# A change to a kernel

A Trainium2 kernel in Tile. Each change is traced through the code before it is run; then its result is given, and at the end why.

## The inputs

From the reference program:

~~~python
D_MODEL = 1024
BATCH = 1
SEQ = 512
DEPTH = 2
D_PLE = 256
D_LRU = 3 * D_MODEL // 4
D_RET = 3 * D_MODEL // 4
D_SGU = D_MODEL // 2
D_MIX = D_LRU + D_RET + D_SGU
LRU_BLOCKS = 8
LRU_BLOCK_DIM = D_LRU // LRU_BLOCKS
CONV_WIDTH = 4
LRU_C = 8.0
RET_HEADS = 6
RET_HEAD_DIM = D_RET // RET_HEADS
RET_CHUNK = 128
ROPE_BASE = 10000.0
SGU_GROUPS = 4
SGU_GROUP_DIM = D_SGU // SGU_GROUPS
SGU_CHUNK = 128
D_IN = 2 * D_LRU + 4 * D_RET + 3 * D_SGU
EPS = 1e-6
kernel_name = "hymba_lru_retention_sgu_trunk"
_first_inputs = setup_inputs
_narrow_inputs = setup_inputs
~~~

The reference program's inputs, by name, type and shape:

~~~text
x: float32 [1, 512, 1024]
p: float32 [2, 1, 512, 256]
positions: int32 [1, 512]
mix_norm: float32 [2, 1024]
w_in: float32 [2, 1024, 6144]
lru_conv_w: float32 [2, 4, 768]
lru_conv_b: float32 [2, 768]
lru_w_a: float32 [2, 8, 96, 96]
lru_b_a: float32 [2, 768]
lru_w_x: float32 [2, 8, 96, 96]
lru_b_x: float32 [2, 768]
lru_lambda: float32 [2, 768]
ret_norm: float32 [2, 768]
sgu_ln_g: float32 [2, 512]
sgu_ln_b: float32 [2, 512]
sgu_w_s: float32 [2, 4, 128, 128]
sgu_b_s: float32 [2, 4, 128]
w_out: float32 [2, 2048, 1024]
ple_norm: float32 [2, 1024]
w_ple_gate: float32 [2, 1024, 1024]
w_ple_proj: float32 [2, 256, 1024]
final_norm: float32 [1024]
~~~

## The kernel

This version passes the check below. Parts that the changes do not touch are left out, as marked.

~~~python
from collections import deque
from contextlib import ExitStack
import numpy as np
import concourse.bass as bass
import concourse.tile as tile
from concourse import mybir
from concourse._compat import with_exitstack
F32 = mybir.dt.float32
F32R = mybir.dt.float32r
I32 = mybir.dt.int32
AF = mybir.ActivationFunctionType
ALU = mybir.AluOpType
P = 128
DM, S, DEPTH = 1024, 512, 2
KD = DM // P
NH, DH = 6, 128
D_LRU, D_RET, D_SGU = 768, 768, 512
RET_DECAY = 1.0 - 2.0 ** (-5.0 - np.arange(6))
CHUNK_DECAY = [float(x) for x in RET_DECAY**128]
# ... lines 20 to 27 stand in the diff
V_LG, V_LB, NVEC = 160, 168, 176
LOOK = 4
WARM = 11
def plan():
# ... lines 32 to 48 stand in the diff
            out += [(l, "oret", f, 768), (l, "oret", f + 1, 768), (l, "olru", f, 768), (l, "olru", f + 1, 768)]
        out += [(l, "p", 0, 1024)]
        for f in range(8):
            out += [(l, "gate", P * f, 1024)]
# ... lines 53 to 63 stand in the diff
def trunk(ctx, tc, a):
    nc = tc.nc
    cp = ctx.enter_context(tc.tile_pool(name="cp", bufs=1))
    wp = ctx.enter_context(tc.tile_pool(name="wp", bufs=4))
    tp = ctx.enter_context(tc.tile_pool(name="tp", bufs=2))
    ps = ctx.enter_context(tc.tile_pool(name="ps", bufs=4, space=bass.MemoryType.PSUM))
# ... lines 70 to 97 stand in the diff
                SC.copy(x[k][0], r[:, S * k : S * k + S])
                V.tensor_sub(x[k][1], r[:, S * k : S * k + S], f32(x[k][0]))
            ready[i] = x
        else:
            hi = wp.tile([P, 1024], F32R, tag="whi", name=f"whi{i}")
            lo = wp.tile([P, 1024], F32R, tag="wlo", name=f"wlo{i}")
            m = rows(chunks[i])
            for c in halves(i, n):
                if i < 2:
                    V.tensor_copy(hi[:m, c], r[:m, c])
                else:
                    SC.copy(hi[:m, c], r[:m, c])
                V.tensor_sub(lo[:m, c], r[:m, c], f32(hi[:m, c]))
            ready[i] = (hi, lo)
# ... lines 112 to 118 stand in the diff
        i = st["use"]
        assert chunks[i][:3] == (l, kind, idx), (chunks[i], l, kind, idx)
        prefetch(i + 1)
        st["use"] += 1
        return ready.pop(i)
    bg = deque()
    side = []
    def step(pe, evict=None, look=LOOK, n_bg=3, pre=None):
        prefetch(st["use"] + look)
        pe()
        for e in side:
            e[0] -= 1
        while side and side[0][0] <= 0:
            side.pop(0)[1]()
        for _ in range(min(n_bg, len(bg))):
            bg.popleft()()
        if pre:
            pre()
        if evict:
            evict()
    def drain():
        while bg:
            bg.popleft()()
    def mm3(out, wh, wl, xh, xl, first, last):
        T.matmul(out, wh, xh, start=first, stop=False)
        T.matmul(out, wh, xl, start=False, stop=False)
        T.matmul(out, wl, xh, start=False, stop=last)
    def bank(tag="mm", bufs=4, shape=(P, S), name="acc"):
        return ps.tile(list(shape), F32, tag=tag, name=name, bufs=bufs)
    cst = cp.tile([P, 4], F32, name="cst")
    V.memset(cst[:, 0:1], float(np.float32(np.pi / 2)))
    V.memset(cst[:, 1:2], 1e-34)
    SC.activation(cst[:, 2:3], cst[:, 0:1], AF.Square)
    vec = cp.tile([P, NVEC], F32, name="vec")
    nc.scalar.dma_start(out=vec, in_=a["vecs"])
    hT = cp.tile([P, KD, S], F32, name="hT")
    for d in range(KD):
# ... lines 156 to 162 stand in the diff
    nc.sync.dma_start(out=ident, in_=a["ident"])
    inv = cp.tile([P, 2], F32, name="inv")
    nc.sync.dma_start(out=inv, in_=a["rope_c"])
    retc = cp.tile([P, 3 * NH], F32, name="retc")
    nc.sync.dma_start(out=retc, in_=a["ret_c"])
    posi = tp.tile([P, S], I32, tag="m2", name="posi")
    nc.sync.dma_start(out=posi, in_=a["positions"].partition_broadcast(P))
    ones = cp.tile([P, P], F32, name="ones")
    V.memset(ones, 1.0)
    mask = cp.tile([P, P], F32, name="mask")
    G.affine_select(mask, ones, pattern=[[1, P]], compare_op=ALU.is_ge, fill=0.0, base=0, channel_multiplier=-1)
    onesr = cp.tile([P, P], F32R, name="onesr")
    V.tensor_copy(onesr, ones)
    warm = bank("o", 1, name="warm")
    for _ in range(WARM):
        T.matmul(warm[:, :P], ones, ones, start=True, stop=True)
    def ret_c(i, h):
        return retc[:, NH * i + h : NH * i + h + 1]
    def col(base, i):
        return vec[:, base + i : base + i + 1]
    def rsqrt(v, n):
# ... lines 184 to 186 left out
        for _ in range(3):
            V.tensor_mul(t, y, y)
            V.scalar_tensor_tensor(t, t, -0.5, v, op0=ALU.mult, op1=ALU.mult)
            V.scalar_tensor_tensor(y, t, 1.5, y, op0=ALU.add, op1=ALU.mult)
        return y
    nrm = {}
    def norm_tile(d, wbase, x):
        h = hT[:, d, :]
        if x is not None:
            SC.activation(x[d][0], h, AF.Copy, scale=col(wbase, d))
            V.scalar_tensor_tensor(x[d][1], h, col(wbase, d), f32(x[d][0]), op0=ALU.mult, op1=ALU.subtract)
        norm_square(d, slice(0, S))
    def norm_square(d, c):
        n = c.stop - c.start
# ... lines 201 to 207 stand in the diff
        else:
            if n < S and d == KD - 1:
                nrm["last"] = sq
            else:
                (V if d == KD - 1 else G).tensor_add(nrm["acc"][:, c], nrm["acc"][:, c], sq[:, :n])
    def norm_stat(t0=0, nt=4, diag=True):
        v = tp.tile([P, nt], F32, tag="nv", name="nv")
        if diag:
            pst = bank("st", 1, (P, 4), name="nst")
            for t in range(nt):
                T.matmul(pst[:, t : t + 1], nrm["acc"][:, P * (t0 + t) : P * (t0 + t) + P], ones[:, 0:1], start=True, stop=True)
            V.tensor_scalar(v, pst, 1.0 / DM, EPS, op0=ALU.mult, op1=ALU.add)
        else:
            pst = [bank(tag, 1, (P, 1), name="nst" + tag) for tag in ("st", "o")]
            for t in range(nt):
                T.matmul(pst[t], nrm["acc"][:, P * (t0 + t) : P * (t0 + t) + P], ones[:, 0:1], start=True, stop=False)
            for t in range(nt):
                T.matmul(pst[t], nrm["last"][:, P * t : P * t + P], ones[:, 0:1], start=False, stop=True)
            for t in range(nt):
                V.tensor_scalar(v[:, t : t + 1], pst[t], 1.0 / DM, EPS, op0=ALU.mult, op1=ALU.add)
        r = rsqrt(v, nt)
        if not diag:
            return r
        rh = tp.tile([P, 4], F32R, tag="rh", name="rh")
# ... lines 232 to 238 stand in the diff
        nrm["r"] = r
    def norm_bcast():
        R = bank("st", 1, name="nR")
        T.matmul(R, onesr, nrm["dg"][0], start=True, stop=False)
        T.matmul(R, onesr, nrm["dg"][1], start=False, stop=True)
        nrm["R"] = tp.tile([P, S], F32, tag="R", name="R", bufs=1)
        SC.copy(nrm["R"], R)
        rn = tp.tile([P, 8], F32, tag="rn", name="rn")
        V.tensor_copy(rn[:, 0:4], nrm["r"])
        V.tensor_mul(rn[:, 4:8], nrm["r"], nrm["r"])
        nrm["rn"] = rn
    def feat_steps(l, y, kinds, evicts, look=LOOK, n_bg=3, mid=None):
        accs = []
        def pe():
            ws = [take(l, *k) for k in kinds]
            for _ in kinds:
                accs.append(bank())
            for k in range(KD):
                for acc, (wh, wl) in zip(accs, ws):
                    mm3(acc, wh[:, P * k : P * k + P], wl[:, P * k : P * k + P], *y[k], k == 0, k == KD - 1)
            if mid:
                mid()
        step(pe, lambda: [e(acc) for e, acc in zip(evicts, accs)], look=look, n_bg=n_bg)
    def tok_steps(l, y, off, evict):
        ws = []
        for th in range(2):
            accs = []
            def pe():
                if not ws:
                    ws.extend([take(l, "inv", (off, 0)), take(l, "inv", (off, 1))])
                acc = bank(shape=(P, 2, 256))
                accs.append(acc)
                for j in range(2):
                    t = slice(P * (2 * th + j), P * (2 * th + j) + P)
                    for k in range(KD):
                        wh, wl = ws[k // 4]
                        c = slice(256 * (k % 4), 256 * (k % 4) + 256)
                        mm3(acc[:, j, :], y[k][0][:, t], y[k][1][:, t], wh[:, c], wl[:, c], k == 0, k == KD - 1)
            step(pe, lambda: evict(th, accs[0]), look=LOOK if th == 0 else LOOK - 2)
    def split_to(x, src, e=None):
        SC.copy(x[0], src)
        (e or V).tensor_sub(x[1], src, f32(x[0]))
    def silu_scaled(acc, name):
        x = tp.tile([P, S], F32, tag="sg", name=f"sx{name}", bufs=3)
        V.tensor_mul(x, acc, nrm["R"])
        g = tp.tile([P, S], F32, tag="sgm", name=f"sg{name}", bufs=1)
        SC.activation(g, x, AF.Sigmoid)
        V.tensor_mul(x, x, g)
        return x
    cosT = cp.tile([P, S], F32, name="cosT")
    sinT = cp.tile([P, S], F32, name="sinT")
    def parts(x, bits, n):
        out = []
        for _ in range(n):
            if x == 0.0:
                break
            e = np.floor(np.log2(x))
            q = 2.0 ** (e - bits + 1)
            h = np.floor(x / q) * q
            out.append(float(h))
            x -= h
# ... lines 300 to 307 stand in the diff
        tmp = cp.tile([P, S], F32, tag="qk", name="angt")
        p2 = float(np.float32(2 * np.pi))
        def red(n, c, out=ang, x=ang):
            return lambda: V.scalar_tensor_tensor(out, n, -c, x, op0=ALU.mult, op1=ALU.add)
        def first():
            V.tensor_copy(ang, posi)
            V.tensor_scalar(ang, ang, inv[:, 0:1], None, op0=ALU.mult)
        def rnd(n, m, x=ang):
            def f():
                V.tensor_scalar(n, x, float(1.0 / m), ROUND, op0=ALU.mult, op1=ALU.add)
                V.tensor_scalar(n, n, -ROUND, None, op0=ALU.add)
            return f
        def last():
# ... lines 321 to 331 left out
    def softplus():
        e, d, s, q = sp_tmp
        V.tensor_scalar(d, lam, -1.0, None, op0=ALU.mult)
        V.tensor_tensor(e, lam, d, op=ALU.max)
        SC.activation(e, e, AF.Exp, scale=-1.0)
        V.tensor_scalar(s, e, 2.0, None, op0=ALU.add)
# ... lines 338 to 345 left out
        V.tensor_scalar(d, d, 0.0, None, op0=ALU.max)
        V.scalar_tensor_tensor(d, e, 2.0, d, op0=ALU.mult, op1=ALU.add)
        V.tensor_scalar(sp4, d, 4.0, None, op0=ALU.mult)
        V.tensor_scalar(spm8, d, -8.0, None, op0=ALU.mult)
    y = act_tiles(SLOTS[0]["y"], "y0_")
    norm_tile(0, V_MIX, y)
    prefetch(1)
    for d in range(1, KD):
        norm_tile(d, V_MIX, y)
    def norm_finish():
        norm_stat()
# ... lines 357 to 363 stand in the diff
                b, r = divmod(at, LB)
                n = min(LB - r, P * c + P - at)
                yield b, r, at - P * c, n
# ... lines 367 to 373 stand in the diff
                for j in range(1, 4):
# ... lines 375 to 393 stand in the diff
        bt = cp.tile([P, 512], F32, tag="qt", name="bt")
# ... lines 395 to 411 stand in the diff
            vv = tp.tile([P, 4], F32, tag="nv", name="lnv")
            V.tensor_mul(vv, mv[:, :, 1], rn[:, 4:8])
# ... lines 414 to 422 stand in the diff
            for c in range(4):
                g = slice(P * c, P * c + P)
                V.scalar_tensor_tensor(bt[:, g], rs[:, g], col(V_LB, 4 * l + c), bs[:, g], op0=ALU.mult, op1=ALU.add)
        def lru_group(g):
            rts, Ts, sTs, wsg = {}, {}, {}, []
            grp = LRU_GROUPS[g]
            def gate_step(gate, b):
                accs = []
                def pe():
                    if not wsg:
                        wsg.extend(take(l, "lg", g))
                    acc = (bank("sc", 2) if gate else bank())[:LB]
                    accs.append(acc)
# ... lines 436 to 442 stand in the diff
                    else:
                        V.tensor_mul(U[:, b, :], U[:, b, :], t)
                step(pe, ev, look=LOOK if (gate == 0 and b == grp[0]) else LOOK - 1, n_bg=1)
            for b in grp:
                for gate in range(2):
# ... lines 448 to 460 stand in the diff
                    u, A = U[:, b, :], rts[b]
                    V.scalar_tensor_tensor(A, A, 1.0, Ts[b], op0=ALU.add, op1=ALU.mult)
                    V.tensor_scalar(A, A, -1.0, 1.0, op0=ALU.mult, op1=ALU.add)
                    V.scalar_tensor_tensor(Ts[b], A, 1.0, sTs[b], op0=ALU.add, op1=ALU.mult)
                    V.tensor_mul(u, u, Ts[b])
# ... lines 466 to 484 stand in the diff
                V.tensor_mul(m1, m1, nrm["R"])
                hold["m1"] = m1
            def u_ev(acc):
                hold["m2"] = tp.tile([P, S], F32, tag="m2", name=f"m2_{c}")
                V.tensor_mul(hold["m2"], hold["m1"], acc)
            def g_ev(acc):
                sg = silu_scaled(acc, f"s{c}")
                m2 = hold["m2"]
                def fin(c=c):
# ... lines 494 to 507 stand in the diff
                        acc = bank()
                        accs.append(acc)
                        for k in range(4):
                            c = slice(256 * k + P * j, 256 * k + P * j + P)
                            mm3(acc, wh[:, c], wl[:, c], *sm[k], k == 0, k == 3)
                def ev():
                    for j in range(2):
# ... lines 515 to 530 stand in the diff
                    t = cp.tile([P, S], F32, tag="qt", name=f"rt{nm}{h}")
                    o = cp.tile([P, S], F32, tag="q" + nm, name=f"{nm}{h}")
                    V.tensor_mul(t[0:64, :], acc[64:128, :], sinT[64:128, :])
                    V.tensor_mul(t[64:128, :], acc[0:64, :], sinT[0:64, :])
                    V.tensor_mul(o, acc, cosT)
                    V.tensor_add(o, o, t)
                    hd[nm] = o
                return f
            def g_ev(acc):
                hd["sg"] = silu_scaled(acc, f"r{h}")
            feat_steps(l, y, [("in", OFF["k"] + P * h)], [rope_ev("k")])
            feat_steps(l, y, [("in", OFF["q"] + P * h)], [rope_ev("q")])
            def scores(h=h, hd=hd):
                k, q = hd["k"], hd["q"]
                kf = tp.tile([P, 8], F32, tag="kf", name=f"kf{h}")
                V.tensor_scalar(kf[:, 0:4], rn[:, 4:8], ret_c(0, h), None, op0=ALU.mult)
# ... lines 547 to 554 stand in the diff
                    c = slice(P * n, P * n + P)
                    T.matmul(b[:, n, :], k[:, c], q[:, c], start=True, stop=True)
                for n in range(3):
                    SC.activation(kn[:, n, :], t[:, n, :], AF.Copy, scale=kf[:, 4 + n : 5 + n])
# ... lines 559 to 582 stand in the diff
                V.tensor_scalar(of[:, 0:4], rn[:, 0:4], ret_c(2, h), None, op0=ALU.mult)
                V.tensor_mul(of[:, 4:8], of[:, 0:4], of[:, 0:4])
                oq = cp.tile([P, 4, P], F32, tag="qt", name="oq")
                SC.activation(oq.rearrange("p a b -> p (a b)"), o, AF.Square)
                v = tp.tile([P, 4], F32, tag="nv", name="ov")
                V.reduce_sum(v, oq, axis=mybir.AxisListType.X)
                V.scalar_tensor_tensor(v, v, 1.0 / DH, of[:, 4:8], op0=ALU.mult, op1=ALU.mult)
                V.tensor_scalar(v, v, EPS, None, op0=ALU.add)
                r = rsqrt(v, 4)
                V.tensor_mul(r, r, of[:, 0:4])
                ob = tp.tile([P, S], F32, tag="sq", name="ob")
                for t in range(4):
                    SC.activation(ob[:, P * t : P * t + P], o[:, P * t : P * t + P], AF.Copy, scale=r[:, t : t + 1])
                hd["ob"] = ob
            def otr(h=h, hd=hd):
                oT = bank("o", 1, name="oT")
                for t in range(4):
                    c = slice(P * t, P * t + P)
                    T.transpose(oT[:, c], hd["ob"][:, c], ident)
                m = tp.tile([P, S], F32, tag="m2", name=f"rm{h}")
                V.scalar_tensor_tensor(m, oT, col(V_RN, l * 6 + h), hd["sg"], op0=ALU.mult, op1=ALU.mult)
                split_to(rm[h], m)
            feat_steps(l, y, [("in", OFF["gr"] + P * h)], [g_ev])
            side.extend([[1, scores], [2, states], [3, omm], [5, otr]])
# ... lines 607 to 613 stand in the diff
                sg = silu_scaled(acc, f"l{c}")
                V.tensor_mul(hc, hc, sg)
                split_to(ml[c], hc)
            feat_steps(l, y, [("in", OFF["gl"] + P * c)], [gl_ev])
        z = act_tiles(SLOTS[l]["y"], f"z{l}_")
        for f in range(0, 8, 2):
            accs = {}
            for kind, x, first in (("oret", rm, True), ("olru", ml, False)):
                for j in range(2):
                    def pe():
                        wh, wl = take(l, kind, f + j)
                        if first:
                            accs[j] = bank()
                        for k in range(6):
                            c = slice(P * k, P * k + P)
                            mm3(accs[j], wh[:, c], wl[:, c], *x[k], first and k == 0, not first and k == 5)
                    def ev():
                        if not first:
                            d = f + j
                            V.tensor_add(hT[:, d, :], hT[:, d, :], accs[j])
                            norm_tile(d, V_PLE + 8 * l, z)
                    step(pe, ev)
        last = l == DEPTH - 1
# ... lines 637 to 643 left out
        for f, tk in tails:
            n = tk.stop - tk.start
            accs = []
            def pe(f=f, tk=tk, n=n, accs=accs):
                nonlocal wpp
                if f not in wg:
                    wg[f] = take(l, "gate", P * f)
                if f % 4 == 0:
                    wpp = take(l, "pp", f // 4)
                acc, b = bank(), bank("sc", 2, name=f"pp{f}")
                accs.extend([acc[:, :n], b[:, :n]])
                wh, wl = wg[f]
                for k in range(KD):
                    c = slice(P * k, P * k + P)
                    mm3(acc[:, :n], wh[:, c], wl[:, c], z[k][0][:, tk], z[k][1][:, tk], k == 0, k == KD - 1)
                for k in range(2):
                    c = slice(S * k + P * (f % 4), S * k + P * (f % 4) + P)
                    mm3(b[:, :n], wpp[0][:, c], wpp[1][:, c], x[k][0][:, tk], x[k][1][:, tk], k == 0, k == 1)
                if f == 1:
                    norm_finish()
            def ev(f=f, tk=tk, n=n, accs=accs):
                g = tp.tile([P, S], F32, tag="sg", name=f"pg_{f}", bufs=3)[:, :n]
                h = hT[:, f, tk]
                V.tensor_mul(g, accs[0], nrm["R"][:, tk])
                SC.activation(g, g, AF.Sigmoid)
                V.tensor_mul(g, g, accs[1])
                V.tensor_add(h, h, g)
                if last:
                    norm_square(f, tk)
                    SC.activation(h, h, AF.Copy, scale=col(V_FIN, f))
                else:
                    norm_tile(f, V_MIX + 8 * (l + 1), y)
# ... lines 676 to 680 left out
    for t0, r in fins:
        for t in range(2):
            tok = slice(P * (t0 + t), P * (t0 + t) + P)
            for half in range(2):
# ... lines 685 to 687 left out
                o = cp.tile([P, S], F32, tag=f"a{32 + 2 * (t0 + t) + half}", name=f"o{t0}{t}{half}")
                if half == 0 or t0 == 0:
                    SC.activation(o, acc, AF.Copy, scale=r[:, t : t + 1])
                else:
                    V.tensor_scalar(o, acc, r[:, t : t + 1], None, op0=ALU.mult)
                nc.sync.dma_start(out=a["out"][tok, S * half : S * half + S], in_=o)
def layout(inp):
    f = np.float32
    w_in, w_out = inp["w_in"], inp["w_out"]
    p = np.ascontiguousarray(inp["p"][:, 0].transpose(0, 2, 1)).reshape(DEPTH, 2, P, S)
# ... lines 698 to 705 stand in the diff
        elif kind == "in":
            x = kt(w_in[l], 0, 8, idx, P)
        elif kind == "inv":
            x = kt(w_in[l], 512 * idx[1], 4, idx[0], 256)
        elif kind == "lg":
            b = LRU_GROUPS[idx]
            x = np.concatenate([inp[w][l, b[0] : b[-1] + 1].transpose(1, 0, 2).reshape(LB, -1) for w in ("lru_w_a", "lru_w_x")], 1)
        elif kind == "osg":
            x = kt(w_out[l], 1536, 4, 256 * idx, 256)
        elif kind == "oret":
# ... lines 716 to 731 left out
    g, at = RET_DECAY[None, :], np.arange(P)[:, None]
# ... lines 733 to 755 left out
~~~

## The check

Each version is built for the chip and then run in the instruction-level simulator with its race detector on. The run must end, and the outputs must be finite and agree with the reference within bounds. A version can fail by a data race, a semaphore race, a deadlock, NaN or inf, wrong values, a read of memory that it has not written, or a refusal by the build. The simulator fills memory that was never written with NaN and refuses most reads of bytes that still belong to an earlier tile. Tile gives a tile its slot at its first write; tiles of one tag take their slots in the order in which the code first writes them, while other ready work may be reordered; a deadlock over slots is found when the kernel is built.

## Change 1, to the kernel above

~~~diff
--- before.py
+++ after.py
@@ -20,8 +20,8 @@
 OFF = {"xl": 0, "gl": 768, "q": 1536, "k": 2304, "v": 3072, "gr": 3840, "u": 4608, "vs": 5120, "gs": 5632}
 EPS = 1e-6
 LB, NB = 96, 8
-LRU_AT = {0: 0, 1: 1, 3: 2}
-LRU_GROUPS = [(0, 1, 2), (3, 4, 5), (6, 7)]
+LRU_GROUPS = [(0, 1), (2, 3), (4, 5), (6, 7)]
+FAST = (("W11", "x11", "X"), ("Ta", "u1", "Y"), ("Tc", "v2", "X"), ("Tb", "v3", "X"), ("Td", "x22", "X"), ("W22", "u4", "Y"), ("W21", "x12", "Z"))
 RSQRT_MAGIC = 1597463007.0
 ROUND = 12582912.0
 V_MIX, V_PLE, V_FIN, V_CW, V_CB, V_BA, V_BX, V_LAM, V_RN = 0, 16, 32, 40, 88, 100, 116, 132, 148
@@ -32,17 +32,16 @@
     out = []
     for l in range(DEPTH):
         out += [(l, "in", OFF["xl"] + P * f, 1024) for f in range(6)]
-        for c in range(2):
-            out += [(l, "inv", (OFF["vs"] + 256 * c, kh), 1024) for kh in range(2)]
+        out += [(l, "fast", (name, c), 1024) for name, _, _ in FAST for c in range(2)]
+        lg = [(l, "lg", g, 2 * LB * len(LRU_GROUPS[g])) for g in range(4)]
         for c in range(4):
-            if c in LRU_AT:
-                out += [(l, "lg", LRU_AT[c], 2 * LB * len(LRU_GROUPS[LRU_AT[c]]))]
+            if c % 2 == 1:
+                out += [lg[c // 2]]
             out += [(l, "in", OFF["u"] + P * c, 1024), (l, "in", OFF["gs"] + P * c, 1024)]
+        out += [(l, "osg", 0, 1024), (l, "osg", 1, 1024), lg[2], (l, "osg", 2, 1024), (l, "osg", 3, 1024), lg[3]]
         for h in range(NH):
-            if h % 2 == 0:
+            if h == 4:
                 out += [(l, "inv", (OFF["v"] + P * h, kh), 1024) for kh in range(2)]
-            if h == 0:
-                out += [(l, "osg", f, 1024) for f in range(4)]
             out += [(l, "in", OFF[n] + P * h, 1024) for n in ("k", "q", "gr")]
         out += [(l, "in", OFF["gl"] + P * f, 1024) for f in range(6)]
         for f in range(0, 8, 2):
@@ -53,11 +52,29 @@
             if f % 4 == 0:
                 out += [(l, "pp", f // 4, 1024)]
     return out
+def loads():
+    out, need = [], []
+    for chunk in plan():
+        l, kind, idx, n = chunk
+        if kind != "fast":
+            out.append(chunk)
+        elif idx[0] == "W11":
+            out.append((l, "quad", ("W11", idx[1]), n))
+        elif idx[0] == "Ta":
+            out.append((l, "quad", ("W12", idx[1]), n))
+        elif idx[0] == "Tc":
+            out.append((l, "quad", ("W22", idx[1]), n))
+        elif idx[0] == "Td":
+            out.append((l, "quad", ("W21", idx[1]), n))
+        need.append(len(out))
+    return out, need
 def rows(chunk):
     return LB if chunk[1] == "lg" else P
 SLOTS = [
-    {"y": range(0, 16), "xc": list(range(16, 28)) + list(range(36, 40)), "lru": range(16, 28), "sgu": range(28, 36), "ret": range(28, 40), "p": range(32, 36)},
-    {"y": range(16, 32), "xc": range(0, 16), "lru": range(0, 12), "sgu": range(32, 40), "ret": list(range(32, 40)) + list(range(12, 16)), "p": range(0, 4)},
+    {"y": range(0, 16), "uy": range(16, 32), "v": range(36, 40), "vs": range(32, 36), "xc": range(16, 20), "sgu": range(22, 30), "v45": (30, 31),
+     "ret": list(range(22, 30)) + list(range(32, 36)), "lru": list(range(36, 40)) + list(range(16, 22)) + [30, 31], "p": range(32, 36)},
+    {"y": range(16, 32), "uy": range(0, 16), "v": range(36, 40), "vs": range(32, 36), "xc": range(0, 4), "sgu": range(6, 14), "v45": (14, 15),
+     "ret": list(range(6, 14)) + list(range(32, 36)), "lru": list(range(36, 40)) + list(range(0, 6)) + [14, 15], "p": range(0, 4)},
     {"y": range(0, 0)},
 ]
 @with_exitstack
@@ -70,28 +87,49 @@
     V, SC, G, T = nc.vector, nc.scalar, nc.gpsimd, nc.tensor
     def f32(t):
         return t.bitcast(F32)
+    def slot_tiles(slots, name):
+        return [cp.tile([P, S], F32, tag=f"a{s}", name=f"{name}{i}") for i, s in enumerate(slots)]
     def act_tiles(slots, name):
         t = [cp.tile([P, S], F32R, tag=f"a{s}", name=f"{name}{i}") for i, s in enumerate(slots)]
         return list(zip(t[0::2], t[1::2]))
     chunks = plan()
-    offs = np.concatenate([[0], np.cumsum([rows(c) * c[3] for c in chunks])])
+    data, need = loads()
+    offs = np.concatenate([[0], np.cumsum([rows(c) * c[3] for c in data])])
     st = {"raw": 0, "cv": 0, "use": 0}
-    raws, ready = {}, {}
+    raws, ready, quads = {}, {}, {}
     def halves(i, n):
         return [slice(0, n // 2), slice(n // 2, n)] if i < 2 else [slice(0, n)]
     def emit_raw():
         i = st["raw"]
-        n, m = chunks[i][3], rows(chunks[i])
-        r = wp.tile([P, 1024], F32, tag="raw", name=f"raw{i}", bufs=2)
+        l, kind, idx, n = data[i]
+        m = rows(data[i])
+        if kind == "quad" and idx[0] == "W11":
+            r = wp.tile([P, 1024], F32, tag="rawq", name=f"rawq{i}", bufs=2)
+        else:
+            r = wp.tile([P, 1024], F32, tag="raw", name=f"raw{i}")
         src = a["wall"][int(offs[i]) : int(offs[i + 1])].rearrange("(p c) -> p c", p=m)
         for c in halves(i, n):
             nc.sync.dma_start(out=r[:m, c], in_=src[:, c])
-        raws[i] = r
+        if kind == "quad":
+            quads[idx] = r
+        else:
+            raws[data[i][:3]] = r
         st["raw"] += 1
+    def quad(name, c):
+        w11, w12, w22, w21 = [quads.get((q, c)) for q in ("W11", "W12", "W22", "W21")]
+        if name == "Ta":
+            V.tensor_add(w11, w11, w12)
+        elif name == "Tc":
+            V.tensor_add(w11, w11, w22)
+        elif name == "Tb":
+            V.tensor_add(w12, w12, w22)
+        elif name == "Td":
+            V.tensor_add(w11, w11, w21)
+        return {"W11": w11, "Ta": w11, "Tc": w11, "Td": w11, "Tb": w12, "W22": w22, "W21": w21}[name]
     def emit_cv():
         i = st["cv"]
-        l, kind, _, n = chunks[i]
-        r = raws.pop(i)
+        l, kind, idx, n = chunks[i]
+        r = quad(*idx) if kind == "fast" else raws.pop(chunks[i][:3])
         if kind == "p":
             x = act_tiles(SLOTS[l]["p"], f"p{l}_")
             for k in range(2):
@@ -112,7 +150,7 @@
         st["cv"] += 1
     def prefetch(upto):
         while st["cv"] < min(upto, len(chunks)):
-            while st["raw"] < min(st["cv"] + 2, len(chunks)):
+            while st["raw"] < min(need[st["cv"]] + 1, len(data)):
                 emit_raw()
             emit_cv()
     def take(l, kind, idx):
@@ -156,7 +194,7 @@
         nc.sync.dma_start(out=hT[:, d, :], in_=a["xT"][:, d, :])
         if d < 2:
             emit_raw()
-    spt = tp.tile([P, S], F32, tag="r0", name="spt", bufs=3)
+    spt = tp.tile([P, S], F32, tag="r0", name="spt")
     lam, *sp_tmp = [spt[:, 2 * NB * i : 2 * NB * i + 2 * NB] for i in range(5)]
     nc.sync.dma_start(out=lam, in_=a["vecs"][:, V_LAM : V_LAM + 2 * NB])
     ident = cp.tile([P, P], F32, name="ident")
@@ -201,7 +239,7 @@
         sq = tp.tile([P, S], F32, tag="sq", name=f"sq{d}")
         SC.activation(sq[:, :n], hT[:, d, c], AF.Square)
         if d == 0:
-            nrm["acc"] = tp.tile([P, S], F32, tag="nacc", name="nacc", bufs=1)
+            nrm["acc"] = tp.tile([P, S], F32, tag="m2", name="nacc")
             nrm["sq0"] = sq
         elif d == 1:
             V.tensor_add(nrm["acc"], nrm["sq0"], sq)
@@ -232,7 +270,7 @@
         rl = tp.tile([P, 4], F32R, tag="rl", name="rl")
         V.tensor_copy(rh, r)
         V.tensor_sub(rl, r, f32(rh))
-        nrm["dg"] = [tp.tile([P, S], F32R, tag=t, name="n" + t, bufs=b) for t, b in (("dg", 1), ("sq", 2))]
+        nrm["dg"] = [tp.tile([P, S], F32R, tag=t, name="n" + t, bufs=b) for t, b in (("sgm", 1), ("sq", 2))]
         for x, dg in zip((rh, rl), nrm["dg"]):
             for t in range(4):
                 V.tensor_scalar(dg[:, P * t : P * t + P], ident, f32(x)[:, t : t + 1], None, op0=ALU.mult)
@@ -300,8 +338,8 @@
         return out
     def rope_tables():
         ang = tp.tile([P, S], F32, tag="m2", name="ang")
-        n1 = tp.tile([P, S], F32, tag="r0", name="n1", bufs=3)
-        n2 = tp.tile([P, S], F32, tag="r1", name="n2", bufs=3)
+        n1 = tp.tile([P, S], F32, tag="r0", name="n1")
+        n2 = tp.tile([P, S], F32, tag="r1", name="n2")
         big = 2 * np.pi * 2.0**14
         c1 = parts(big, 9, 5)
         c2 = parts(2 * np.pi, 9, 5)
@@ -357,7 +395,38 @@
         norm_bcast()
     for l in range(DEPTH):
         U = cp.tile([LB, NB, S], F32, tag="U", name="U")
-        xc = act_tiles(SLOTS[l]["xc"], f"xc{l}_")
+        xc = {}
+        def lru_split(g):
+            def f():
+                for b, x in zip(LRU_GROUPS[g], act_tiles(SLOTS[l]["xc"], f"xc{l}{g}_")):
+                    SC.copy(x[0][:LB], U[:, b, :])
+                    V.tensor_sub(x[1][:LB], U[:, b, :], f32(x[0])[:LB])
+                    xc[b] = x
+            return f
+        uy = act_tiles(SLOTS[l]["uy"], f"uy{l}_")
+        def fast_sums(j):
+            z = [tp.tile([P, S], F32, tag="sq", name=f"fz{j}{i}") for i in range(2)]
+            e = [tp.tile([P, 2, 256], F32, tag="m2", name=f"fe{j}{i}") for i in range(2)]
+            def sums():
+                for i in range(2):
+                    SC.activation(z[i], hT[:, 2 * j + i, :], AF.Copy, scale=col(V_MIX + 8 * l, 2 * j + i))
+                n1, n2 = slice(0, 256), slice(256, 512)
+                V.tensor_sub(e[0][:, 0, :], z[0][:, n2], z[1][:, n2])
+                V.tensor_sub(e[0][:, 1, :], e[0][:, 0, :], z[0][:, n1])
+                V.tensor_sub(e[1][:, 0, :], z[0][:, n1], z[0][:, n2])
+                V.tensor_add(e[1][:, 1, :], z[1][:, n1], e[0][:, 1, :])
+            def split():
+                for i in range(2):
+                    split_to(uy[2 * j + i], e[i].rearrange("p a b -> p (a b)"))
+            return [sums, split]
+        def fast_operand(name, k, t):
+            if name[0] == "x":
+                x, c = y[2 * k + int(name[2]) - 1], 256 * (int(name[1]) - 1)
+            else:
+                i = ("u1", "v2", "v3", "u4").index(name)
+                x, c = uy[2 * k + i // 2], 256 * (i % 2)
+            c = slice(c + P * t, c + P * t + P)
+            return x[0][:, c], x[1][:, c]
         def blocks(c):
             at = P * c
             while at < P * c + P:
@@ -367,7 +436,7 @@
                 at += n
         def conv(c):
             def f(acc):
-                u = tp.tile([P, S], F32, tag="r1", name=f"xcv{c}", bufs=3)
+                u = tp.tile([P, S], F32, tag="r1", name=f"xcv{c}")
                 xs = tp.tile([P, S], F32, tag="sg", name=f"xs{c}", bufs=3)
                 V.tensor_mul(xs, acc, nrm["R"])
                 SC.activation(u, xs, AF.Identity, scale=col(V_CW, l * 24 + 18 + c), bias=col(V_CB, l * 6 + c))
@@ -375,19 +444,13 @@
                     V.scalar_tensor_tensor(u[:, j:], xs[:, : S - j], col(V_CW, l * 24 + 6 * (3 - j) + c), u[:, j:], op0=ALU.mult, op1=ALU.add)
                 for b, r, r0, n in blocks(c):
                     nc.scalar.dma_start(out=U[r : r + n, b, :], in_=u[r0 : r0 + n, :])
-                for b in range(NB):
-                    if P * c < LB * b + LB <= P * c + P:
-                        def sp(b=b):
-                            SC.copy(xc[b][0][:LB], U[:, b, :])
-                            V.tensor_sub(xc[b][1][:LB], U[:, b, :], f32(xc[b][0])[:LB])
-                        bg.append(sp)
             return f
         feat_steps(l, y, [("in", 0), ("in", P)], [conv(0), conv(1)], mid=norm_finish)
+        bg.extend([f for j in range(4) for f in fast_sums(j)])
         for c in range(2, 6):
             feat_steps(l, y, [("in", P * c)], [conv(c)])
             if l == 0 and c == 2:
                 softplus()
-                bg.extend(rope_tables())
         rn = nrm["rn"]
         bs = cp.tile([P, 512], F32, tag="qk", name="bs")
         ws = cp.tile([P, 4, P], F32, tag="qq", name="ws")
@@ -395,17 +458,46 @@
         nc.sync.dma_start(out=bs, in_=a["sgu_b_s"][l].partition_broadcast(P))
         nc.sync.dma_start(out=ws, in_=a["wsT"][l])
         G.affine_select(ws, ws, pattern=[[0, 4], [1, P]], compare_op=ALU.is_ge, fill=0.0, base=0, channel_multiplier=-1)
-        vs = [tp.tile([P, 4, 256], F32, tag="v4", name=f"vs{c}") for c in range(2)]
+        vs = slot_tiles(SLOTS[l]["vs"], f"vs{l}_")
+        v4 = slot_tiles(SLOTS[l]["v"], f"v{l}_")
         bst = tp.tile([P, 4, 2, 6], F32, tag="bst", name="bst", bufs=1)
         mv = tp.tile([P, 4, 2], F32, tag="mv", name="mv", bufs=1)
-        def vs_evict(c):
-            def f(th, acc):
-                SC.copy(vs[c][:, 2 * th : 2 * th + 2, :], acc)
-                def stats():
-                    for j in range(2):
-                        V.bn_stats(bst[:, 2 * th + j, c, :], vs[c][:, 2 * th + j, :])
-                bg.append(stats)
-            return f
+        def ln_stats(t):
+            for c in range(2):
+                V.bn_stats(bst[:, t, c, :], vs[t][:, 256 * c : 256 * c + 256])
+        banks = {}
+        def fast_step(i):
+            name, xn, at = FAST[i]
+            first = i in (0, 1, 6)
+            def pe():
+                ws = [take(l, "fast", (name, c)) for c in range(2)]
+                if first:
+                    banks[at] = [bank() for _ in range(2)]
+                for t in range(2):
+                    for k in range(4):
+                        wh, wl = ws[k // 2]
+                        c = slice(512 * (k % 2), 512 * (k % 2) + 512)
+                        xh, xl = fast_operand(xn, k, t)
+                        mm3(banks[at][t], xh, xl, wh[:, c], wl[:, c], first and k == 0, k == 3)
+            def ev():
+                for t in range(2):
+                    acc = banks[at][t]
+                    if i == 0:
+                        SC.copy(v4[t], acc)
+                    elif i == 2:
+                        SC.copy(vs[t], acc)
+                    elif i == 3:
+                        SC.copy(vs[2 + t], acc)
+                        V.tensor_sub(vs[2 + t], banks["Y"][t], vs[2 + t])
+                        ln_stats(2 + t)
+                    elif i == 4:
+                        SC.copy(v4[2 + t], acc)
+                    elif i == 5:
+                        V.tensor_sub(vs[t], acc, vs[t])
+                        ln_stats(t)
+                    elif i == 6:
+                        V.tensor_add(v4[t], acc, v4[t])
+            step(pe, ev, n_bg=2)
         def ln_apply():
             for t in range(4):
                 V.bn_aggr(mv[:, t, :], bst[:, t, :, :])
@@ -414,9 +506,8 @@
             V.tensor_scalar(vv, vv, EPS, None, op0=ALU.add)
             r = rsqrt(vv, 4)
             V.tensor_mul(r, r, rn[:, 0:4])
-            for c in range(2):
-                for t in range(4):
-                    V.tensor_scalar(vs[c][:, t, :], vs[c][:, t, :], mv[:, t, 0:1], r[:, t : t + 1], op0=ALU.subtract, op1=ALU.mult)
+            for t in range(4):
+                V.tensor_scalar(vs[t], vs[t], mv[:, t, 0:1], r[:, t : t + 1], op0=ALU.subtract, op1=ALU.mult)
         def bias_rows():
             rs = bank("o", 1, name="rs")
             T.matmul(rs, ones, ws.rearrange("p a b -> p (a b)"), start=True, stop=True)
@@ -436,7 +527,7 @@
                     c = LB * (gate * len(grp) + b - grp[0])
                     mm3(acc, wsg[0][:LB, c : c + LB], wsg[1][:LB, c : c + LB], xc[b][0][:LB], xc[b][1][:LB], True, True)
                 def ev():
-                    t = tp.tile([P, S], F32, tag=f"r{gate}", name=f"rg{gate}{b}", bufs=3)[:LB]
+                    t = tp.tile([P, S], F32, tag=f"r{gate}", name=f"rg{gate}{b}")[:LB]
                     SC.activation(t, accs[0], AF.Sigmoid, bias=col(V_BA if gate == 0 else V_BX, l * NB + b)[:LB])
                     if gate == 0:
                         rts[b] = t
@@ -448,13 +539,13 @@
                     gate_step(gate, b)
             def tanh_exp():
                 for b in grp:
-                    Ts[b] = tp.tile([P, S], F32, tag="r1", name=f"lT{b}", bufs=3)[:LB]
+                    Ts[b] = tp.tile([P, S], F32, tag="r1", name=f"lT{b}")[:LB]
                     SC.activation(Ts[b], rts[b], AF.Tanh, scale=sp4[:LB, l * NB + b : l * NB + b + 1])
                 for b in grp:
                     SC.activation(rts[b], rts[b], AF.Exp, scale=spm8[:LB, l * NB + b : l * NB + b + 1])
             def sqrts():
-                for o, b in enumerate(grp):
-                    sTs[b] = tp.tile([P, S], F32, tag="sq" if o < 2 else "dg", name=f"sT{b}", bufs=2 if o < 2 else 1)[:LB]
+                for b in grp:
+                    sTs[b] = tp.tile([P, S], F32, tag="sq", name=f"sT{b}")[:LB]
                     SC.activation(sTs[b], Ts[b], AF.Sqrt, bias=cst[:LB, 1:2])
             def recur(b):
                 def f():
@@ -466,19 +557,22 @@
                     V.tensor_tensor_scan(u, A, u, 0.0, op0=ALU.mult, op1=ALU.add)
                 return f
             bg.extend([tanh_exp, sqrts] + [recur(b) for b in grp])
-        for c in range(2):
-            tok_steps(l, y, OFF["vs"] + 256 * c, vs_evict(c))
-        bg.append(ln_apply)
         drain()
-        bias_rows()
+        for i in range(6):
+            fast_step(i)
+        bg.extend([ln_apply, bias_rows])
+        fast_step(6)
+        drain()
+        if l == 0:
+            bg.extend(rope_tables())
         sm = act_tiles(SLOTS[l]["sgu"], f"sm{l}_")
         for c in range(4):
             hold = {}
             def mix():
                 mx = bank("o", 1, (P, 4, P), name="mx")
                 for n in range(4):
-                    T.matmul(mx[:, n, :], vs[c // 2][:, n, P * (c % 2) : P * (c % 2) + P], ws[:, c, :], start=True, stop=True)
-                m1 = tp.tile([P, 4, P], F32, tag="nacc", name=f"m1_{c}", bufs=1)
+                    T.matmul(mx[:, n, :], vs[n][:, P * c : P * c + P], ws[:, c, :], start=True, stop=True)
+                m1 = tp.tile([P, 4, P], F32, tag="m2", name=f"m1_{c}")
                 b = bt[:, P * c : P * c + P].unsqueeze(1).to_broadcast([P, 4, P])
                 V.scalar_tensor_tensor(m1, mx, col(V_LG, 4 * l + c), b, op0=ALU.mult, op1=ALU.add)
                 m1 = m1.rearrange("p a b -> p (a b)")
@@ -494,14 +588,23 @@
                     V.tensor_mul(m2, m2, sg)
                     split_to(sm[c], m2)
                 bg.append(fin)
-            if c in LRU_AT:
+            if c % 2 == 1:
                 drain()
-                lru_group(LRU_AT[c])
+                lru_group(c // 2)
             feat_steps(l, y, [("in", OFF["u"] + P * c)], [u_ev], mid=mix)
+            if c % 2 == 0:
+                bg.append(lru_split(c // 2))
             feat_steps(l, y, [("in", OFF["gs"] + P * c)], [g_ev])
         def sgu_out():
             for f in range(4):
                 accs = []
+                if f == 1:
+                    bg.append(lru_split(2))
+                elif f == 2:
+                    drain()
+                    lru_group(2)
+                elif f == 3:
+                    bg.append(lru_split(3))
                 def pe():
                     wh, wl = take(l, "osg", f)
                     for j in range(2):
@@ -515,16 +618,19 @@
                         d = 2 * f + j
                         V.tensor_add(hT[:, d, :], hT[:, d, :], accs[j])
                 step(pe, ev)
-        rm = None
-        v4 = None
+        drain()
+        sgu_out()
+        drain()
+        lru_group(3)
+        rm = act_tiles(SLOTS[l]["ret"], f"rm{l}_")
+        def values(h, n):
+            if h < 4:
+                return v4[n][:, P * h : P * h + P]
+            return v45[n // 2].rearrange("p (a b) -> p a b", a=2)[:, n % 2, P * (h % 2) : P * (h % 2) + P]
         for h in range(NH):
-            if h % 2 == 0:
-                v4 = tp.tile([P, 4, 256], F32, tag="v4", name=f"v{h}")
-                tok_steps(l, y, OFF["v"] + P * h, lambda th, acc: SC.copy(v4[:, 2 * th : 2 * th + 2, :], acc))
-            if h == 0:
-                drain()
-                sgu_out()
-                rm = act_tiles(SLOTS[l]["ret"], f"rm{l}_")
+            if h == 4:
+                v45 = slot_tiles(SLOTS[l]["v45"], f"v45{l}_")
+                tok_steps(l, y, OFF["v"] + P * h, lambda th, acc: SC.copy(v45[th].rearrange("p (a b) -> p a b", a=2), acc))
             hd = {}
             def rope_ev(nm):
                 def f(acc):
@@ -547,8 +653,8 @@
                 V.tensor_scalar(kf[:, 4:8], rn[:, 4:8], ret_c(1, h), None, op0=ALU.mult)
                 b = bank("sc", 2, (P, 4, P), name="sc")
                 t = bank("sc", 2, (P, 4, P), name="kt")
-                s = tp.tile([P, 4, P], F32, tag="r1", name=f"s{h}", bufs=3)
-                kn = tp.tile([P, 4, P], F32, tag="r0", name=f"kn{h}", bufs=3)
+                s = tp.tile([P, 4, P], F32, tag="r1", name=f"s{h}")
+                kn = tp.tile([P, 4, P], F32, tag="r0", name=f"kn{h}")
                 for n in range(3):
                     T.transpose(t[:, n, :], k[:, P * n : P * n + P], ident)
                 for n in range(4):
@@ -559,24 +665,22 @@
                 for n in range(4):
                     V.scalar_tensor_tensor(s[:, n, :], b[:, n, :], kf[:, n : n + 1], mask, op0=ALU.mult, op1=ALU.mult)
                 hd["s"], hd["kn"] = s, kn
-            def states(h=h, hd=hd, v4=v4):
-                e = slice(P * (h % 2), P * (h % 2) + P)
+            def states(h=h, hd=hd):
                 kv = bank("st", 1, (P, 4, P), name="kv")
-                st_ = tp.tile([P, 4, P], F32, tag="r1", name=f"st{h}", bufs=3)
+                st_ = tp.tile([P, 4, P], F32, tag="r1", name=f"st{h}")
                 for n in range(3):
-                    T.matmul(kv[:, n, :], hd["kn"][:, n, :], v4[:, n, e], start=True, stop=True)
+                    T.matmul(kv[:, n, :], hd["kn"][:, n, :], values(h, n), start=True, stop=True)
                 for n in range(3):
                     if n == 0:
                         V.tensor_copy(st_[:, 0, :], kv[:, 0, :])
                     else:
                         V.scalar_tensor_tensor(st_[:, n, :], st_[:, n - 1, :], CHUNK_DECAY[h], kv[:, n, :], op0=ALU.mult, op1=ALU.add)
                 hd["st"] = st_
-            def omm(h=h, hd=hd, v4=v4):
+            def omm(h=h, hd=hd):
                 o = bank("o", 1, name="o")
-                e = slice(P * (h % 2), P * (h % 2) + P)
                 for n in range(4):
                     c = slice(P * n, P * n + P)
-                    T.matmul(o[:, c], hd["s"][:, n, :], v4[:, n, e], start=True, stop=n == 0)
+                    T.matmul(o[:, c], hd["s"][:, n, :], values(h, n), start=True, stop=n == 0)
                     if n:
                         T.matmul(o[:, c], hd["q"][:, c], hd["st"][:, n - 1, :], start=False, stop=True)
                 of = tp.tile([P, 8], F32, tag="of", name=f"of{h}")
@@ -607,7 +711,7 @@
             side.sort(key=lambda e: e[0])
         ml = act_tiles(SLOTS[l]["lru"], f"ml{l}_")
         for c in range(6):
-            hc = tp.tile([P, S], F32, tag="r0", name=f"hc{c}", bufs=3)
+            hc = tp.tile([P, S], F32, tag="r0", name=f"hc{c}")
             for b, r, r0, n in blocks(c):
                 nc.scalar.dma_start(out=hc[r0 : r0 + n, :], in_=U[r : r + n, b, :])
             def gl_ev(acc):
@@ -698,8 +802,11 @@
     def kt(w, r0, n, f0, nf):
         return w[r0 : r0 + n * P, f0 : f0 + nf].reshape(n, P, nf).transpose(1, 0, 2)
     arrs = []
-    for l, kind, idx, n in plan():
-        if kind == "p":
+    for l, kind, idx, n in loads()[0]:
+        if kind == "quad":
+            k, f0 = int(idx[0][1]) - 1, OFF[("v", "vs")[int(idx[0][2]) - 1]]
+            x = np.stack([w_in[l][P * j : P * j + P, f0 : f0 + 512] for j in (4 * idx[1] + k, 4 * idx[1] + 2 + k)], 1)
+        elif kind == "p":
             x = p[l].transpose(1, 0, 2)
         elif kind == "pp":
             x = kt(inp["w_ple_proj"][l], 0, 2, 512 * idx, 512)
~~~

### Trace

1. The diff in order.
- Constants: `LRU_GROUPS` becomes four pairs; `FAST` names seven products.
- `plan`, `loads`: the vs weights and the v weights of heads 0-3 become 14 "fast" chunks per layer, fed by 8 "quad" loads; osg and lg are reordered.
- `SLOTS`: the tags a0..a39 are redistributed.
- `emit_raw`, `quad`, `emit_cv`, `prefetch`: new tag "rawq" (2 slots); "raw" goes to 4; sums are made in place.
- Tags: r0, r1 go from 3 to 2; "nacc", "dg", "v4" go away; "m2", "sgm" take over.
- `lru_split`, `fast_sums`, `fast_step`, `values`: new producers and readers of xc, uy, vs, v4, v45.
- `layout`: quad packing.

2. Is the algebra right? Let X1, X2 be the even and odd k tiles of a pair, with tokens 0-255 (n1) and 256-511 (n2). In `x11`, `x[2]` selects feature tile 2k+0 and `x[1]` selects the token half. Thus x12 is n1 of the odd tile, and x21 is n2 of the even tile. W11 = v weights on even tiles, W12 = vs on even, W21 = v on odd, W22 = vs on odd. Wanted: v(n1)=x11W11+x12W21; vs(n1)=x11W12+x12W22; v(n2)=x21W11+x22W21; vs(n2)=x21W12+x22W22.
The sums are u1=x21-x22, v2=u1-x11, v3=x11-x21, u4=x12+v2 = x12+x21-x22-x11.

3. The weights: `quad` overwrites w11. Ta=W11+W12; Tc=W11+W12+W22; Tb=W12+W22; Td=W11+W12+W22+W21? A sign question arises, since Winograd uses differences.
Bank X: x11W11, copied to v4[0:2], then plus v2·Tc (copied to vs[0:2]), then v3·Tb (copied to vs[2:4]), then x22·Td (copied to v4[2:4]). Bank Y: u1·Ta + u4·W22. Z: x12·W21.
v(n1)=x11W11+Z: correct by step 6's addition.
vs(n1)=Y-vs[t], where vs[t]=x11W11+v2Tc. Y = (x21-x22)(W11+W12)+(x12+v2)W22. Difference: u1(W11+W12)+x12W22+v2W22-x11W11-(u1-x11)(W11+W12+W22) = x12W22+v2W22-x11W11+x11(W11+W12)-v2W22 = x12W22+x11W12. Correct.

4. vs(n2) = Y at i=3 minus X after v3. At i=3, Y holds u1·Ta only. X = x11W11+v2Tc+v3Tb. Y-X = u1(W11+W12)-x11W11-(u1-x11)(W11+W12+W22)-(x11-x21)(W12+W22) = -u1W22+x11(W12+W22)-x11W12-x11W22+x21(W12+W22) = x21W12+x22W22. Correct.
v(n2) = X after x22Td: X before = u1Ta-x21W12-x22W22 = x21W11-x22W11-x22W12-x22W22. Adding x22(W11+W12+W22+W21) gives x21W11+x22W21. Correct, so the additive signs are right.

5. Weight mutation order. The conversions run in FAST order per c: W11, Ta, Tc, Tb, Td, W22, W21. `Ta` mutates w11 after W11 was split. `Tb` mutates w12 while Tc already used w12 through w11. W22 and W21 are never mutated. All follow cv order and Tile tracks the tile accesses.
Packing: `quad` takes rows 4c+k and 4c+2+k, k=0 for W1x. In `pe`, k=0..3 uses `ws[k // 2]`, so k=1 is tiles 2 and 3: row 4·0+2+0=2. k=3 is ws[1], second block, tile 6. This matches `y[2 * k + ...]`.

6. Do the raw slots suffice? Load order: W11c0, W11c1 (rawq), then W12c0, W12c1, W22c0, W22c1, W21c0, W21c1 on "raw" with 4 slots. W12 is last read at Tb, W22 at cv of W22, W21 at cv of W21. `need` for Td c0 is the count through W21c0, which takes the slot of W12c0, last read at Tb c0. `prefetch` allows `need+1`: at Tc c1 (chunk 5) need is 6 quads, so W21c0 is emitted before Tb.
Its DMA then waits for W12c0's release, which needs Tb c0's later code. Is that a cycle? The DMA on sync waits for the V adds and splits of Tb, which do not depend on W21. V's Tb follows Tc, which needs W22c1, issued earlier. No cycle. W21c1 is emitted at Td c0, after W12c1's last read at Tb c1.
After W21c1 come lg/in chunks on raw: one ahead goes into W22c0's slot, when cv is Td c1, and waits for W22c0's split, which needs only earlier loads. At W22 c0, need is still 8, no new load. `raw` order holds.

7. Before that, ordinary "in" chunks preceding W11: at the last xl chunk need+1 emits W11c0 early. At the second layer, rawq's former tile W11 was last read at Td. Fine. The initial two `emit_raw` calls inside the hT loop use data[0], data[1], both "in"; raws are keyed by chunk triple, unique per layer.

8. whi/wlo have 4 slots while `fast_step` takes 2 and `step` prefetches use+4. Before pe, cv reaches use+4, so four pairs are in flight, then `take` calls prefetch(i+1) only. At `ev`, nothing more. Next step prefetches 4 beyond use, whose last two overwrite the pairs just consumed. That closes.
For lru groups, `wsg` is held over four gate_steps with LOOK-1=3: one held plus three. osg at `step(pe, ev)` with LOOK: nothing held, as group 2 ended. The plan has osg0, osg1, lg2, osg2, osg3, lg3; `sgu_out` runs osg 0, 1, then group 2 at f==2, then osg 2, 3; after it comes group 3. Order matches. For c=1: drain, `lg0`, then u1; plan matches. c=3 takes lg1.

9. Slot lifetimes, layer 0: uy a16-a31, vs a32-a35, v4 a36-a39. uy ends with step 5 (u4). xc a16-a19 first written at lru_split(0), after c=0's u step; two pairs per group. sm a22-a29, created after step 6. a20, a21 remain for ml. v45 a30, a31. rm a22-a29 plus a32-a35: sm last read in osg 3, vs in mix, both earlier. ml: a36-a39 (v4 last read head 3), a16-a21, a30, a31 (v45).
`states` and `omm` of head 5 run at due 2 and 3 steps later, in the gl loop. `split_to(ml[0])` takes pair (a36,a37), c=5 takes a30,a31. Head 5's omm is due at the third gl step, before c=5. v4's last read is head 3's omm, done during head 4.

10. v45 is rebound at h=4 while head 3's side items remain; `values(h, n)` reads v4 for h<4, so the late binding does no harm. v45's a30 was uy, done. "p" a32-a35 for layer 0: read in ppp tails and written when cv reaches p. rm uses a32-a35 as pairs 4 and 5, read through the last oret at f=6. p's conversion comes by prefetch of LOOK 4: plan order is oret6, oret7, olru6, olru7, p. The same p-against-rm overlap is ordered by the rm reads on TensorE, which need no later ScalarE work.

11. Now the tag "m2" in `tp`, 2 slots: `tile_pool(name="tp", bufs=2)`, with no override on any "m2" tile. First writers in code order: `posi` (DMA during setup), `nacc` (`V.tensor_add(nrm["acc"], ...)` at d == 1), then for layer 0 `fe00`, `fe01`, `fe10`, `fe11`, ..., and only later `ang`. Who releases each?
- `nacc`: last read by the matmuls of `norm_stat`, run as `mid` of the first feat step. Its slot is free afterwards.
- `posi`: its reader is `V.tensor_copy(ang, posi)` in `first`, inside `rope_tables`. The removed line `bg.extend(rope_tables())` stood at c == 2; the new one stands after `fast_step(6)` and the drain.

12. Trip j=0 of `fast_sums`: `V.tensor_sub(e[0][:, 0, :], ...)` takes nacc's slot. `V.tensor_sub(e[1][:, 0, :], ...)` needs a second slot; the other holds posi. Can e[0] go first? No: `V.tensor_add(e[1][:, 1, :], z[1][:, n1], e[0][:, 1, :])` reads e[0] with e[1] already begun, and `split` of e[0] follows, so e[0] lives until e[1] has a slot.
Can posi go first? Its read writes `ang`, itself an "m2" tile that comes after every fe tile in the tag's write order, and it also lacks a slot: two are held by posi and e[0]. So e[1] waits for posi's release, posi's release waits for ang, and ang waits behind e[1]. No schedule breaks this cycle.

13. Is posi perhaps released by some other path? The declaration and DMA are untouched: `posi = tp.tile([P, S], I32, tag="m2", name="posi")`. The slot cannot be dropped before its accessor. In the old code nacc had its own tag, so posi and ang filled the two m2 slots and posi went free before any other m2 tile. That arrangement is what the change removes.

14. Remaining places, briefly. In PSUM, X and Y hold all four "mm" banks; Z's two at i == 6 follow the evictions of X at i=4 and Y at i=5. Each `start=True` opens its own whole-bank tile, so the Trainium skill's bit clearing over a 2 KiB bank harms no neighbour. Mid-group reads of X and Y are synchronised, which the Trainium skill allows.

15. Forecast: the algebra, weight order and a-slots close. The m2 cycle of posi, fe01 and ang is certain on every schedule and is met at build, before any run, so a deadlock over slots is expected.

Verdict before the run: it deadlocks (chance of passing: 4 in 100).

### Result

The version deadlocked.

~~~text
DeadlockException: Deadlock detected!
Tile fz10_332 (needed by I-391, InstActivation from kernel.py::412) is waiting for a slot of tag 'sq' of pool 'tp' (bufs=2); all of that tag's slots are held by fz00_328, fz01_329.
Tile raw12_636 (needed by I-637, InstDMACopy from kernel.py::112) is waiting for a slot of tag 'raw' of pool 'wp' (bufs=4); all of that tag's slots are held by raw10_594, raw11_629, raw8_487, raw9_537.
Tile rawq89_4194 (needed by I-4195, InstDMACopy from kernel.py::112) is waiting for a slot of tag 'rawq' of pool 'wp' (bufs=2); all of that tag's slots are held by rawq6_350, rawq7_433.
Tile fe01_331 (needed by I-385, InstTensorTensor from kernel.py::416) is waiting for a slot of tag 'm2' of pool 'tp' (bufs=2); all of that tag's slots are held by fe00_330, posi_96.
Tile whi12_670 (needed by I-672, InstTensorCopy from kernel.py::147) is waiting for a slot of tag 'whi' of pool 'wp' (bufs=4); all of that tag's slots are held by whi10_632, whi11_639, whi8_540, whi9_597.
Tile xc01_0_1229 (needed by I-1233, InstTensorCopy from kernel.py::402) is waiting for a slot of tag 'a16' of pool 'cp' (bufs=1); all of that tag's slots are held by xc00_0_1014.
Tile kf2_2143 (needed by I-2144, InstTensorScalarPtr from kernel.py::652) is waiting for a slot of tag 'kf' of pool 'tp' (bufs=2); all of that tag's slots are held by kf0_1786, kf1_1960.
Tile of2_2263 (needed by I-2264, InstTensorScalarPtr from kernel.py::687) is waiting for a slot of tag 'of' of pool 'tp' (bufs=2); all of that tag's slots are held by of0_1897, of1_2080.
If the tiles on a line above must be live at the same time, raise bufs= for their tag or give some of them another tag.
  line 859, in kernel: with tile.TileContext(nc) as tc:
~~~

## Why change 1 failed

Another version passed the same check. Against the failing version:

~~~diff
--- before.py
+++ after.py
@@ -177,10 +177,10 @@
     def drain():
         while bg:
             bg.popleft()()
-    def mm3(out, wh, wl, xh, xl, first, last):
-        T.matmul(out, wh, xh, start=first, stop=False)
-        T.matmul(out, wh, xl, start=False, stop=False)
-        T.matmul(out, wl, xh, start=False, stop=last)
+    def mm3(out, wh, wl, xh, xl, first, last, more=False):
+        T.matmul(out, wh, xh, start=first, stop=False, skip_group_check=more)
+        T.matmul(out, wh, xl, start=False, stop=False, skip_group_check=more)
+        T.matmul(out, wl, xh, start=False, stop=last, skip_group_check=more)
     def bank(tag="mm", bufs=4, shape=(P, S), name="acc"):
         return ps.tile(list(shape), F32, tag=tag, name=name, bufs=bufs)
     cst = cp.tile([P, 4], F32, name="cst")
@@ -203,7 +203,9 @@
     nc.sync.dma_start(out=inv, in_=a["rope_c"])
     retc = cp.tile([P, 3 * NH], F32, name="retc")
     nc.sync.dma_start(out=retc, in_=a["ret_c"])
-    posi = tp.tile([P, S], I32, tag="m2", name="posi")
+    cosT = cp.tile([P, S], F32, name="cosT")
+    sinT = cp.tile([P, S], F32, name="sinT")
+    posi = cosT.bitcast(I32)
     nc.sync.dma_start(out=posi, in_=a["positions"].partition_broadcast(P))
     ones = cp.tile([P, P], F32, name="ones")
     V.memset(ones, 1.0)
@@ -323,8 +325,6 @@
         SC.activation(g, x, AF.Sigmoid)
         V.tensor_mul(x, x, g)
         return x
-    cosT = cp.tile([P, S], F32, name="cosT")
-    sinT = cp.tile([P, S], F32, name="sinT")
     def parts(x, bits, n):
         out = []
         for _ in range(n):
@@ -478,7 +478,7 @@
                         wh, wl = ws[k // 2]
                         c = slice(512 * (k % 2), 512 * (k % 2) + 512)
                         xh, xl = fast_operand(xn, k, t)
-                        mm3(banks[at][t], xh, xl, wh[:, c], wl[:, c], first and k == 0, k == 3)
+                        mm3(banks[at][t], xh, xl, wh[:, c], wl[:, c], first and k == 0, k == 3, more=not first)
             def ev():
                 for t in range(2):
                     acc = banks[at][t]
~~~

The line that names the cycle is the "m2" one: `fe01_331` waits while the tag's two slots are held by `fe00_330` and `posi_96`. The rule comes from the text of the check and the message: a tag's tiles get their slots in the code's order of first writes, and `tp` has `bufs=2`.

`posi` takes one slot in the setup. The change puts `nacc` on "m2" as well, and `fe00` follows into its slot after `norm_stat`. `fe01` then needs posi's slot. posi's only printed reader, `V.tensor_copy(ang, posi)`, writes another "m2" tile. The change moved `bg.extend(rope_tables())` from `c == 2` to after `fast_step(6)`, and `ang` comes behind all eight `fe` tiles. The move alone does not decide this: `fast_sums` is queued on `bg` before the `c == 2` step, so `ang` would stand behind them there too. `fe00` cannot go free either: `V.tensor_add(e[1][:, 1, :], ..., e[0][:, 1, :])` reads it while writing `fe01`.

The lines on "sq", "raw" and "whi" likely follow: `fz00` and `fz01` await the instructions that write `fe01`, which read them last, and `raw12` and `whi12` await fast products lacking later `uy` tiles. "rawq", "a16", "kf" and "of" likely follow too.

Hunks 2 and 3 cure it: `cosT` is allocated earlier and `posi = cosT.bitcast(I32)`, so posi holds no "m2" slot. Before the change, `nacc` had its own tag and no `fe` tiles stood between `posi` and `ang`.

On a chip. The build stops while the instructions are being ordered, so no program exists and nothing reaches a chip.

The trace in hindsight. The forecast was right. Steps 11 and 12 decided it; the message names the same holders, `fe00` and `posi`, and the same waiter, `fe01`.

One false step: step 14, "Mid-group reads of X and Y". `mm3(..., first and k == 0, k == 3)` sets stop at the end of every product, so each read falls after a closed group, and the following product adds to that closed group with `start=False`. The trace did not examine that adding; hunks 1 and 4 of the other version set `skip_group_check` on exactly those products, and touch no slot.

Step 6's count agrees with the message: the fifth "raw" quad, W21c0, is `raw12`, waiting for W12c0's `raw8`. The result by itself leaves the algebra of steps 2 to 4 open; the other version, which keeps it, passed the simulator.

To carry over. When a change moves tiles onto a shared tag or moves a tile's last reader later, list that tag's tiles in order of first write. Check that each held tile's last reader does not itself write a tile of that tag that stands behind the one waiting.
